# A change to a kernel

A Trainium2 kernel in raw Bass. Each change is traced through the code before it is run; then its result is given, and at the end why.

## The inputs

From the reference program:

~~~python
D_MODEL = 1024
BATCH = 1
SEQ = 512
DEPTH = 2
DEC_BATCH = 8
DEC_SEQ = 1
PAST_LEN = 2048
PAGE_SIZE = 128
N_A_LAYERS = DEPTH // 2
N_B_LAYERS = DEPTH - N_A_LAYERS
HEAD_DIM = 64
D_MEM = D_MODEL // 4
N_MEM_HEADS = D_MEM // HEAD_DIM
N_MEM_TOK = 256
D_RNN = D_MODEL - D_MEM
N_LRU_BLOCKS = D_RNN // HEAD_DIM
LRU_BLOCK = D_RNN // N_LRU_BLOCKS
CONV_W = 4
LRU_C = 8.0
N_HEADS = D_RNN // HEAD_DIM
N_KV_GROUPS = 4
HEADS_PER_GROUP = N_HEADS // N_KV_GROUPS
CMP_LEN = 32
CMP_STRIDE = 16
CMP_HID = 2 * HEAD_DIM
SEL_LEN = 64
N_SEL = 16
WINDOW = 512
N_BUCKETS = 32
MAX_DISTANCE = 1024
N_GROUPS = 4
EXPERTS_PER_GROUP = 8
N_EXPERTS = N_GROUPS * EXPERTS_PER_GROUP
D_EXPERT = 128
TOP_K_IN_GROUP = 2
ALPHA = (2 * DEPTH) ** 0.25
BETA = (8 * DEPTH) ** -0.25
Q_BLOCK = 128
LN_EPS = 1e-5
NEG = -1e30
FORCE = 1e9
SCALE = HEAD_DIM ** -0.5
D_IN_A = 2 * D_RNN + D_MEM
D_IN_B = N_HEADS * HEAD_DIM + 3 * N_HEADS + D_MEM
D_KV_SHARED = 3 * 2 * N_KV_GROUPS * HEAD_DIM
~~~

The reference program's inputs, by name, type and shape:

~~~text
x_prompt: float32 [1, 512, 1024]
x_sample: float32 [8, 1, 1024]
mem_prompt: float32 [1, 256, 1024]
cache_cmp_kv: float32 [160, 128, 2, 4, 64]
cache_slc_kv: float32 [160, 128, 2, 4, 64]
cache_win_kv: float32 [8, 512, 2, 4, 64]
cache_mem_kv: float32 [2, 8, 256, 2, 4, 64]
state_lru_h: float32 [1, 8, 768]
state_conv: float32 [1, 8, 3, 768]
page_table: int32 [8, 16]
w_in_a: float32 [1, 1024, 1792]
conv_w: float32 [1, 4, 768]
conv_b: float32 [1, 768]
w_rg: float32 [1, 12, 64, 64]
b_rg: float32 [1, 768]
w_ig: float32 [1, 12, 64, 64]
b_ig: float32 [1, 768]
lru_lambda: float32 [1, 768]
w_in_b: float32 [1, 1024, 1060]
w_kv_shared: float32 [1024, 1536]
cmp_pe: float32 [2, 32, 64]
cmp_w1: float32 [2, 2048, 128]
cmp_b1: float32 [2, 128]
cmp_w2: float32 [2, 128, 64]
rel_bias: float32 [32, 12]
w_mem_kv: float32 [2, 1024, 512]
w_out: float32 [2, 1024, 1024]
ln1_g: float32 [2, 1024]
ln1_b: float32 [2, 1024]
ln2_g: float32 [2, 1024]
ln2_b: float32 [2, 1024]
w_router_g: float32 [2, 1024, 4]
b_router_g: float32 [2, 4]
w_router_e: float32 [2, 1024, 32]
b_router_e: float32 [2, 32]
w_exp_gate: float32 [2, 32, 1024, 128]
w_exp_up: float32 [2, 32, 1024, 128]
w_exp_down: float32 [2, 32, 128, 1024]
~~~

## The kernel

This version passes the check below. Parts that the changes do not touch are left out, as marked.

~~~python
import math
from contextlib import ExitStack
import numpy as np
import concourse.bass as bass
from concourse import mybir
F32 = mybir.dt.float32
I32 = mybir.dt.int32
ALU = mybir.AluOpType
ACT = mybir.ActivationFunctionType
AX = mybir.AxisListType
P = 128
D = 1024
KT = D // P
T = 512
B = 8
TOK = T + B
HALF = TOK // 2
QT = T // P
RT = 104
NRT = TOK // RT
HD = 64
GRP = 4
HPG = 3
NH = GRP * HPG
# ... lines 25 to 28 left out
NCP = 31
NREL = NCP + 8 * (QT - 1)
# ... lines 31 to 35 left out
EPG = 8
MEM = 256
ALPHA = 4 ** 0.25
SCALE = 0.125
# ... lines 40 to 42 left out
ROWS = B * NH
# ... lines 44 to 47 left out
C_KV = C_MOE0 + 3 * UNITS
# ... lines 49 to 57 left out
for _name, _w in [("ln1g", 16), ("ln1b", 16), ("ln2g", 16), ("ln2b", 16), ("cb", 6), ("cw", 24), ("brg", 6),
                  ("big", 6), ("lam", 6), ("b1", 2), ("pe", 32), ("valid", 1), ("h0", 48), ("st", 144)]:
    PK[_name] = (_n, _n + _w)
    _n += _w
NPK = _n
# ... lines 63 to 81 stand in the diff
def build(nc, dr):
    ctx = ExitStack()
    with ctx:
        def sb(name, shape, dt=F32):
            return ctx.enter_context(nc.sbuf_tensor("sb_" + name, shape, dt))
        def sem(name):
            return ctx.enter_context(nc.semaphore(name))
        ring = sb("ring", [P, RING, D])
        X = sb("X", [P, KT, TOK])
        R = sb("R", [P, KT, TOK])
        MIX = sb("MIX", [P, KT, TOK])
        compK = sb("compK", [P, B, 2, P])
        compV = sb("compV", [P, B, 256])
        memK = sb("memK", [P, 2, 2, MEM])
        memV = sb("memV", [P, 2, 2, 256])
# ... lines 97 to 99 left out
        ident = sb("ident", [P, P])
# ... lines 101 to 107 left out
        pages = sb("pages", [1, P], I32)
        b1e = sb("b1e", [P, 2])
        slot_i = sb("slot_i", [P, NRT], I32)
# ... lines 111 to 117 stand in the diff
        arena = sb("arena", [P, AR])
        PS = ctx.enter_context(nc.psum_tensor("PS", [P, 8, 512], F32))
        def ar(off, *dims):
            n = int(np.prod(dims))
            assert off + n <= AR, (off, dims)
            v = arena[:, off:off + n]
            if len(dims) == 1:
                return v
            names = "abcde"[:len(dims)]
            pat = f"p ({' '.join(names)}) -> p {' '.join(names)}"
            return v.rearrange(pat, **{names[i]: dims[i] for i in range(1, len(dims))})
        def pcol(name, i, n=1):
            a = PK[name][0] + i
            return pk[:, a:a + n]
# ... lines 132 to 139 left out
        rrow = Mf[0:NH, 2100:2740]
        cmpB = ar(22500, NREL, NH)
# ... lines 142 to 148 left out
        qT = ar(0, 6, TOK)
        mq1 = ar(3120, 2, TOK)
        KT_ = {"slc": ar(4160, 2, TOK), "win": ar(5200, 2, TOK)}
        VT_ = {"slc": ar(6240, 5, 256), "win": ar(7520, 5, 256)}
        kcT = ar(8800, 2, NCP)
        vcp = ar(8864, 256)
        gates = ar(9120, 5, 36)
# ... lines 156 to 171 left out
        vrow_parts = [(0, 0, B, Mf[0:1, 0:2048]), (1, 0, 6, Mf[0:1, 2048:3584]), (1, 6, B, Mf[0:1, 3640:4152])]
        def vrow(i, b):
            for part, b0, b1, v in vrow_parts:
# ... lines 175 to 184 stand in the diff
        sg = [ar(P * i, P) for i in range(2)]
        hidm = [ar(256 + P * i, P) for i in range(2)]
# ... lines 187 to 221 left out
        w1_in = sem("w1_in")
# ... lines 223 to 226 left out
        lin_act = sem("lin_act")
        lin_dve = sem("lin_dve")
        tab_ready = sem("tab_ready")
        tab_moved = sem("tab_moved")
# ... lines 231 to 243 left out
        at_done = sem("at_done")
        u2_done = sem("u2_done")
        sq_done = sem("sq_done")
        lru_done = sem("lru_done")
        bd_in = sem("bd_in")
# ... lines 249 to 260 stand in the diff
        os_turned = sem("os_turned")
        sv_land = [sem("sv_land0"), sem("sv_land1")]
# ... lines 263 to 269 left out
        ds_t, ds_pt, ds_o, ds_out = sem("ds_turned"), sem("ds_moved"), sem("ds_values"), sem("ds_out")
# ... lines 271 to 315 left out
        stores = sem("stores")
        dve_chain = sem("dve_chain")
        def at_least(eng, s, v):
            if not (isinstance(v, int) and v <= 0):
                eng.wait_ge(s, v)
# ... lines 321 to 328 left out
        both = [(0, HALF), (HALF, HALF)]
        tiles5 = [(i * P, P) for i in range(QT)] + [(T, B)]
        def halves(ap):
            return ap.rearrange("p (h t) -> p h t", h=2)
        FILLS = ([("mem", 0)] * 4 + [("mem", 1)] * 4 + [("slck", b) for b in range(B)] +
                 [("wink", 0), ("wink", 4), ("winv", 0), ("winv", 4)] + [("slcv", b) for b in range(B)])
        F_SLCK, F_WINK, F_WINV, F_SLCV = 8, 16, 18, 20
        def fill_landed(eng, f):
# ... lines 337 to 339 left out
            eng.wait_ge(kv_land[f % 2], sum(256 if FILLS[g][0][:3] == "slc" else 16 for g in range(f % 2, f + 1, 2)))
        mem_half = [Rf[:, 2048 * i:2048 * i + 2048].rearrange("p (b x) -> p b x", b=4) for i in range(2)]
        ring4 = ring[:, 0:4, :].rearrange("p s x -> p (s x)")
# ... lines 343 to 385 stand in the diff
            js = range(8 * half, 8 * half + 8)
            pgs = [eng.value_load(pages[0:1, bass.ds(b * PAGES + j, 1)], min_val=0, max_val=NPOOL - 1) for j in js]
            eng.wait_ge(kv_used, max(f - 1, 8) if f < F_SLCV else {0: 8, 1: F_WINV + 1}.get(f - F_SLCV, f - 1))
# ... lines 389 to 397 left out
        def _(sp):
# ... lines 399 to 471 left out
            for f in range(8, F_SLCV):
                kind, b0 = FILLS[f]
# ... lines 474 to 476 left out
                else:
                    sp.wait_ge(kv_used, max(f - 1, 8))
                    sp.dma_start(buf.rearrange("p (b x) -> p b x", b=4),
                                 dr[kind][b0:b0 + 4].rearrange("b p x -> p b x")).then_inc(landed, 16)
# ... lines 481 to 486 left out
            sp.dma_start(TH, bass.AP(tensor=rows.tensor, offset=rows.offset + 127,
                                     ap=[[NH * 640 - 1, P], [640, NH], [1, T]])).then_inc(th_in, 16)
# ... lines 489 to 491 left out
            sp.wait_ge(os_turned, 1)
            for c in range(C_OUT1, C_MOE1):
                load_chunk(c)
# ... lines 495 to 501 stand in the diff
            pool.dma_start(dr["rd_rows"], dram_rows(dr["rd"].rearrange("(o h) m -> o (h m)", o=1), P)
                           ).then_inc(rd_stored, 16)
            lin_moved(pool, 8)
            pool.dma_start(dr["o_memk"], memK[:]).then_inc(stores, 16)
# ... lines 506 to 511 stand in the diff
            pool.dma_start(dr["o_xr"], xtail[:]).then_inc(stores, 16)
            pool.wait_ge(lru_done, 1)
            pool.dma_start(dr["o_h"], rT[:, :, T - 1:TOK]).then_inc(stores, 16)
# ... lines 515 to 556 left out
        def _(pe):
# ... lines 558 to 654 left out
            def sample_mem(layer):
# ... lines 656 to 673 left out
                for b in range(B):
                    if b % 4 == 0:
                        fill_landed(pe, f + 2 + b // 4)
                    for kt in range(2):
                        for pair in range(2):
                            n = b * 4 + pair * 2
                            mm = pe.matmul(PS[:, 6, n:n + 2],
                                           mem_half[b // 4][:, b % 4, kt * 256 + pair * P:kt * 256 + pair * P + P],
                                           PTM[layer][:, kt, n:n + 2], start=(n == 0 and kt == 0),
# ... lines 683 to 731 stand in the diff
                    for k in range(KT):
# ... lines 733 to 739 left out
            def moe(layer):
# ... lines 741 to 825 left out
                for rt in range(NRT):
# ... lines 827 to 829 left out
                    for k in range(KT):
                        mm = pe.transpose(PS[:, 2 * (rt % 2) + k // 4, (k % 4) * RT:(k % 4) * RT + RT],
                                          rows_tm[rt][0:RT, k * P:k * P + P], ident[0:RT, 0:RT])
                    mm.then_inc(fin_ready, 1)
            pe.wait_ge(gate_sig, 12)
# ... lines 835 to 841 stand in the diff
            norm(0)
# ... lines 843 to 924 left out
            for b in range(B):
# ... lines 926 to 934 left out
                if b % 4 == 3:
# ... lines 936 to 956 stand in the diff
            norm(2)
# ... lines 958 to 960 left out
        def _(act):
            act.dma_start(memT, dr["memT"]).then_inc(mem_in, 16)
            for dst, src in CONSTS:
                act.dma_start(dst, src).then_inc(const_in, 16)
            act.dma_start(w1p, dr["w1p"]).then_inc(w1_in, 16)
# ... lines 966 to 968 left out
            def move(out, in_, scale=1.0):
                return act.activation(out, in_, ACT.Copy, scale=scale)
            for c in range(8):
                bank = unit_ready(c)
# ... lines 973 to 1001 left out
            for c in range(C_INA, C_OUT0):
                bank = unit_ready(c)
                src = PS[:, bank:bank + 2, 0:HALF]
# ... lines 1005 to 1007 left out
                elif n < 12:
                    move(halves(xrT[:, n - 6, :]), src).then_inc(lin_act, 1)
                else:
                    move(halves(mq0[:, n - 12, :]), src, SCALE).then_inc(lin_act, 1)
            for n in range(12):
                act.wait_ge(gmm_done, n + 1)
                b0 = 4 + 2 * (n % 2)
                act.activation(halves((rT, iT)[n // 6][:, n % 6, :]), PS[:, b0:b0 + 2, 0:HALF], ACT.Sigmoid,
                               bias=pcol("brg" if n < 6 else "big", n % 6)).then_inc(gate_sig, 1)
# ... lines 1017 to 1020 left out
            for t in range(RNN):
                act.wait_ge(u2_done, t + 1)
                act.activation(MIX[:, t, :], MIX[:, t, :], ACT.Sqrt, scale=-1.0).then_inc(sq_done, 1)
            def sample_mem(layer):
# ... lines 1025 to 1061 stand in the diff
                    act.activation(MIX[:, :, a:a + m], R[:, :, a:a + m], ACT.Square).then_inc(sqr_ready, 1)
                for hf, (a, m) in enumerate(both):
# ... lines 1064 to 1067 left out
                for k in range(KT):
                    act.activation(X[:, k, :], R[:, k, :], ACT.Identity, bias=pcol(b, 8 * (n // 2) + k),
                                   scale=pcol(g, 8 * (n // 2) + k)).then_inc(x_ready, 1)
            def moe(layer):
                c0, u0, g0 = C_MOE[layer], UNITS * layer, SLOTS * layer
                for n in range(2 * NRT):
                    act.wait_ge(xs_ready, 2 * NRT * layer + n + 1)
                    rt, h = divmod(n, 2)
                    move(rows_tm[rt][0:RT, h * 512:h * 512 + 512], PS[0:RT, n % 4, :]).then_inc(xs_moved, 1)
# ... lines 1077 to 1112 left out
            for n in range(12):
                bank = unit_ready(C_KV + n)
                br, kv, pair = n // 4, (n // 2) % 2, n % 2
                src = PS[:, bank:bank + 2, 0:HALF]
                if br == 0:
                    move(halves(cmpT[:, kv, pair, :]), src).then_inc(lin_act, 1)
                elif kv == 0:
                    move(halves(KT_[("", "slc", "win")[br]][:, pair, :]), src).then_inc(lin_act, 1)
                else:
                    v = VT_[("", "slc", "win")[br]]
                    move(v[:, 0:QT, pair * P:pair * P + P], PS[:, bank, :].rearrange("p (t x) -> p t x", t=QT))
                    move(v[0:B, QT, pair * P:pair * P + P], PS[0:B, bank + 1, 0:P]).then_inc(lin_act, 1)
# ... lines 1125 to 1131 stand in the diff
            act.activation(gates[0:B, QT, :], PS[0:B, bank + 1, 0:36], ACT.Sigmoid).then_inc(lin_act, 1)
            lin_moved(act, lin_index[C_INB + 8] + 1)
            act.dma_start(dr["gd"], gates[0:B, QT, :]).then_inc(g_stored, 16)
            for kv in range(2):
                act.wait_ge(cp_h, kv + 1)
                act.activation(hgp[:, kv].rearrange("p g c -> p (g c)"), PS[:, 4 + 2 * kv, 0:GRP * NCP],
                               ACT.Gelu_apprx_tanh, bias=b1e[:, kv:kv + 1]).then_inc(cp_g, 1)
            act.wait_ge(g_stored, 16)
            act.dma_start(g96[0:ROWS], dr["gd"].rearrange("b (h x) -> (b h) x", x=3)).then_inc(g96_in, 16)
# ... lines 1141 to 1145 left out
            act.activation(Lc[0:ROWS, 0:NC], Lc[0:ROWS, 0:NC], ACT.Exp, bias=st[0:ROWS, 4:5],
                           accum_out=st[0:ROWS, 5:6]).then_inc(dc_exp, 1)
# ... lines 1148 to 1150 left out
            act.activation(L96[0:ROWS, 0:PAST + 1], L96[0:ROWS, 0:PAST + 1], ACT.Exp, bias=st[0:ROWS, 8:9],
                           accum_out=st[0:ROWS, 9:10]).then_inc(ds_exp, 1)
            act.wait_ge(ds_max, 2)
            act.activation(Lw[0:ROWS, 0:T + 1], Lw[0:ROWS, 0:T + 1], ACT.Exp, bias=st[0:ROWS, 12:13],
                           accum_out=st[0:ROWS, 13:14]).then_inc(ds_exp, 1)
# ... lines 1156 to 1160 left out
        def _(dve):
            chain = [0]
            def link(ins):
                chain[0] += 1
                ins.then_inc(dve_chain, 1)
                dve.wait_ge(dve_chain, chain[0])
            dve.memset(onesD[:], 1.0 / D).then_inc(memset_done, 1)
            dve.memset(tabx[32:33, :], NEG).then_inc(memset_done, 1)
            dve.wait_ge(const_in, 16 * len(CONSTS))
            lam = pcol("lam", 0, 6)
            s = [sp8[:, i, :] for i in range(6)]
# ... lines 1172 to 1188 stand in the diff
            link(dve.tensor_scalar(s[3], s[1], 2.0, None, ALU.add))
            link(dve.reciprocal(s[4], s[3]))
# ... lines 1191 to 1240 left out
            def sample_queries(layer):
                z, q = QZM[layer], (mq0, mq1)[layer]
                link(dve.memset(z, 0.0))
                for h2 in range(2):
                    r0 = 64 * h2
                    for pair in range(2):
                        v = z[r0:r0 + 64].rearrange("p (b x) -> p b x", x=68)
                        ins = dve.tensor_copy(v[:, :, pair * 34 + h2:pair * 34 + h2 + 1],
                                              q[r0:r0 + 64, pair, T:TOK].rearrange("p (b o) -> p b o", o=1))
                return ins
            def sample_mem(layer):
# ... lines 1252 to 1262 left out
                for h2 in range(2):
                    r0 = 64 * h2
# ... lines 1265 to 1315 stand in the diff
                    bank = lin_bank(c0 + m)
                    dve.scalar_tensor_tensor(out=halves(R[:, m, :]), in0=halves(X[:, m, :]), scalar=ALPHA,
                                             in1=PS[:, bank:bank + 2, 0:HALF], op0=ALU.mult, op1=ALU.add
# ... lines 1319 to 1490 left out
            for g2 in range(2):
                for odd in range(2):
                    for kv in range(2):
                        ins = dve.tensor_copy(cmpZ[64 * odd:64 * odd + 64, kv, g2:GRP:2, :],
                                              cmpT[64 * g2:64 * g2 + 64, kv, :, odd:T:2])
            ins.then_inc(z_done, 1)
            dve.wait_ge(cp_o, 1)
            dve.tensor_copy(kcT, PS[:, 4, P:P + 2 * NCP].rearrange("p (a c) -> p a c", a=2)).then_inc(cp_done, 1)
            dve.wait_ge(cp_o, 2)
            dve.tensor_copy(vcp[0:NCP], PS[0:NCP, 5, P:P + 256]).then_inc(cp_done, 1)
            lin_moved(dve, lin_index[C_OUT1])
            link(dve.memset(QZ, 0.0))
            for g2 in range(2):
                r0 = 64 * g2
# ... lines 1505 to 1512 stand in the diff
            dve.wait_ge(dc_s, 1)
            r = slice(0, ROWS)
            s1 = lambda i: st[r, i:i + 1]
            link(dve.tensor_tensor(Lc[r, 0:NC], PS[r, 6, 0:NC], bias96[0:ROWS, 31:31 + 16 * (NC - 1) + 1:16], ALU.add))
            dve.tensor_reduce(s1(4), Lc[r, 0:NC], AX.X, ALU.max, negate=True).then_inc(dc_max, 1)
# ... lines 1518 to 1567 left out
            dve.tensor_copy(OS[0:NH].rearrange("p (a x) -> p a x", a=4), PS[0:NH, 0:4, :]).then_inc(os_moved, 1)
            dve.wait_ge(th_in, 16)
# ... lines 1570 to 1586 stand in the diff
            router(1)
# ... lines 1588 to 1594 left out
def one_hot(dist, rows):
    at = np.where(dist < 0, 32, bucket(dist))
# ... lines 1597 to 1622 left out
    for layer in range(2):
# ... lines 1624 to 1637 left out
    valid = (np.arange(P) >= 31).astype(np.float32)[:, None]
# ... lines 1639 to 1696 left out
    dr = {k: nc.dram_tensor(k, list(v.shape), mybir.dt.from_np(v.dtype), kind="ExternalInput").ap()
          for k, v in dram.items()}
# ... lines 1699 to 1706 left out
    mem = np.stack([np.stack([tokens(o["o_memk"][:, layer]),
                              o["o_memv"][:, layer].transpose(1, 0, 2).reshape(MEM, 256)], axis=1)
                    for layer in range(2)]).reshape(2, 1, MEM, 2, 4, HD)
# ... lines 1710 to 1714 left out
    slc, win = rows
# ... lines 1716 to 1723 left out
~~~

## The check

Each version is built for the chip and then run in the instruction-level simulator with its race detector on. The run must end, and the outputs must be finite and agree with the reference within bounds. A version can fail by a data race, a semaphore race, a deadlock, NaN or inf, wrong values, a read of memory that it has not written, or a refusal by the build. The simulator fills memory that was never written with NaN and refuses most reads of bytes that still belong to an earlier tile.

## Change 1, to the kernel above

~~~diff
--- before.py
+++ after.py
@@ -63,19 +63,33 @@
 ROWC = 2 * NSB + EGRP + EPG
 RK_UP, RK_128, RK_8, RK_T4, RK_T5, RK_TOK = 0, 104, 232, 240, 244, 249
 NRK = RK_TOK + NRT
-def attention_jobs():
-    jobs = [(0, qt, "mem", h) for qt in range(QT) for h in range(4)]
+def attention_duos():
+    duos = [(0, qt, "mem", pair, 0) for qt in range(QT) for pair in range(2)]
     for qt in range(QT):
-        for h in range(NH):
-            jobs += [(1, qt, br, h) for br in ("cmp", "slc", "win")]
-        jobs += [(1, qt, "mem", h) for h in range(4)]
-    return jobs
-JOBS = attention_jobs()
-L_JOBS = [range(0, 16), range(16, len(JOBS))]
-VALUE_JOBS = [16 + 18 * b + 12 for b in range(B)]
+        duos += [(1, qt, "nsa", pair, hh) for pair in range(2) for hh in range(HPG)]
+        duos += [(1, qt, "mem", pair, 0) for pair in range(2)]
+    return duos
+DUOS = attention_duos()
+L_DUOS = [range(0, 8), range(8, len(DUOS))]
+VALUE_DUOS = [8 + 3 + 3 * b for b in range(B)]
+S_ORDER = {"nsa": [("slc", 0), ("slc", 1), ("win", 0), ("win", 1), ("cmp", 0), ("cmp", 1)],
+           "mem": [("mem", 0), ("mem", 1)]}
+E_ORDER = {"nsa": [("slc", 0), ("slc", 1), ("win", 0), ("win", 1), ("cmp", 0), ("cmp", 1)],
+           "mem": [("mem", 0), ("mem", 1)]}
+T_ORDER = {"nsa": [("slc", 0), ("slc", 1), ("win", 0), ("win", 1), ("cmp", 0)], "mem": [("mem", 0), ("mem", 1)]}
+A_ORDER = {"nsa": ["slc", "win", "cmp"], "mem": ["mem"]}
+B_ORDER = {"nsa": ["slc", "win"], "mem": ["mem"]}
+def count_through(order, d, what):
+    return sum(len(order[DUOS[i][2]]) for i in range(d)) + order[DUOS[d][2]].index(what) + 1
+def count_all(order, d):
+    return sum(len(order[DUOS[i][2]]) for i in range(d + 1))
 def bcast(ap, at, n):
     dims = [list(x) for x in ap.ap]
     dims.insert(at + 1, [0, n])
+    return bass.AP(tensor=ap.tensor, offset=ap.offset, ap=dims)
+def spread(ap, at, step, n):
+    dims = [list(x) for x in ap.ap]
+    dims.insert(at + 1, [step, n])
     return bass.AP(tensor=ap.tensor, offset=ap.offset, ap=dims)
 def dram_rows(ap, n):
     return bass.AP(tensor=ap.tensor, offset=ap.offset, ap=[[0, n]] + [list(x) for x in ap.ap][1:])
@@ -111,7 +125,7 @@
         tok_i = sb("tok_i", [P, SLOTS], I32)
         place_i = sb("place_i", [1, SLOTS], I32)
         st = sb("st", [P, 64])
-        jst = sb("jst", [P, 4, 8])
+        jst = sb("jst", [P, 4, 3, 6])
         sp8 = sb("sp8", [P, 6, 6])
         xtail = sb("xtail", [P, RNN, 3 + B])
         AR = 23988
@@ -175,10 +189,14 @@
                 if part == i and b0 <= b < b1:
                     return v[:, (b - b0) * 256:(b - b0) * 256 + 256]
         TH = ar(10800, NH, T)
-        Sb = [ar(16944 + 512 * i, T) for i in range(2)]
-        Pb = [ar(17968 + 512 * i, T) for i in range(2)]
-        PTb = [ar(18992 + 512 * i, T) for i in range(2)]
-        mixTM = [ar(20016 + 1024 * i, D) for i in range(2)]
+        compVf = compV[:, :, :].rearrange("p b x -> p (b x)")
+        compKf = compK[:, :, :, :].rearrange("p b a c -> p (b a c)")
+        P_MEM0 = [ar(16944 + 512 * i, 2, MEM) for i in range(3)]
+        PT_MEM0 = ar(18480, 2, MEM)
+        P_ROWS = [v.rearrange("p (x h k) -> p x h k", x=2, h=2) for v in (ar(16944, 2048), ar(18992, 2048), compVf)]
+        PT_ROWS = compKf.rearrange("p (x h k) -> p x h k", x=2, h=2)
+        P_CMP = [ar(9312 + 64 * i, 2, 32) for i in range(3)]
+        PT_CMP = ar(9504, 2, P)
         QZM = [ar(20272, 544), ar(12432, 544)]
         LM = [ar(21296, MEM), ar(17072, MEM)]
         PTM = [ar(21552, 2, MROWS), ar(17328, 2, MROWS)]
@@ -249,12 +267,12 @@
         s_done = sem("s_done")
         max_done = sem("max_done")
         exp_done = sem("exp_done")
+        scaled = sem("scaled")
         pt_ready = sem("pt_ready")
-        pt_done = sem("pt_done")
+        pt_act = sem("pt_act")
+        pt_dve = sem("pt_dve")
         v_done = sem("v_done")
-        o_done = sem("o_done")
-        mt_ready = sem("mt_ready")
-        mt_done = sem("mt_done")
+        o_moved = sem("o_moved")
         kv_land = [sem("kv_land0"), sem("kv_land1")]
         sv_added = sem("sv_added")
         os_moved = sem("os_moved")
@@ -343,43 +361,52 @@
         OS = ring[:, 4:6, :].rearrange("p s x -> p (s x)")
         def kv_buf(f):
             return (ring4, Rf[:, 0:4096])[f % 2] if f >= F_SLCV else (Rf[:, 0:4096], kvb1)[f % 2]
-        def job_tiles(j):
-            layer, qt, br, h = JOBS[j]
-            return {"cmp": 1, "mem": 2}.get(br, qt + 1)
-        def job_nk(j):
-            layer, qt, br, h = JOBS[j]
+        def duo_nk(d, br):
+            layer, qt, kind, pair, hh = DUOS[d]
             return {"cmp": NCP, "mem": MEM}.get(br, (qt + 1) * P)
-        def job_place(j):
-            layer, qt, br, h = JOBS[j]
-            qs = slice(qt * P, qt * P + P)
+        def duo_tiles(d, br):
+            nk = duo_nk(d, br)
+            return [(a, min(P, nk - a)) for a in range(0, nk, P)]
+        def duo_scores(d, br, half):
+            layer, qt, kind, pair, hh = DUOS[d]
+            qs, r0 = slice(qt * P, qt * P + P), 64 * half
             if br == "mem":
-                r0, pair = 64 * (h % 2), h // 2
                 return (mq0, mq1)[layer][r0:r0 + 64, pair, qs], memK[r0:r0 + 64, layer, pair, :]
-            g, hh = divmod(h, HPG)
-            r0, pair = 64 * (g % 2), g // 2
             q = qT[r0:r0 + 64, pair * HPG + hh, qs]
             if br == "cmp":
                 return q, kcT[r0:r0 + 64, pair, :]
-            return q, KT_[br][r0:r0 + 64, pair, 0:job_nk(j)]
-        def job_value(j, kt):
-            layer, qt, br, h = JOBS[j]
-            g = h // HPG
+            return q, KT_[br][r0:r0 + 64, pair, 0:duo_nk(d, br)]
+        def duo_bank(d, br, half):
+            if br == "cmp":
+                return PS[:, 7, 32 * half:32 * half + NCP]
+            return PS[:, {"win": 2}.get(br, 0) + half, 0:duo_nk(d, br)]
+        def duo_probs(d, br, half):
+            if DUOS[d][0] == 0:
+                return P_MEM0[d % 3][:, half, :]
+            if br == "cmp":
+                return P_CMP[d % 3][:, half, 0:NCP]
+            return P_ROWS[d % 3][:, 1 if br == "win" else 0, half, 0:duo_nk(d, br)]
+        def duo_turned(d, br, half):
+            if DUOS[d][0] == 0:
+                return PT_MEM0[:, half, :]
+            if br == "cmp":
+                return PT_CMP[:, half, :]
+            return PT_ROWS[:, 1 if br == "win" else 0, half, :]
+        def duo_value(d, br, half, kt):
+            layer, qt, kind, pair, hh = DUOS[d]
+            a = 128 * pair + 64 * half
             if br == "mem":
-                return memV[:, layer, kt, h * 64:h * 64 + 64]
+                return memV[:, layer, kt, a:a + 64]
             if br == "cmp":
-                return vcp[0:NCP, g * 64:g * 64 + 64]
-            return VT_[br][:, kt, g * 64:g * 64 + 64]
-        def job_column(j):
-            layer, qt, br, h = JOBS[j]
-            if br == "mem":
-                return (0 if layer == 0 else 768) + h * 64
-            g, hh = divmod(h, HPG)
-            return ((g // 2) * HPG + hh) * P + 64 * (g % 2)
-        def last_job(layer, qt):
-            return max(j for j in L_JOBS[layer] if JOBS[j][1] == qt)
-        LASTS = {last_job(layer, qt): (layer, qt) for layer in range(2) for qt in range(QT)}
-        def turns_before(layer, qt):
-            return QT + 2 * qt if layer else qt
+                return vcp[0:NCP, a:a + 64]
+            return VT_[br][:, kt, a:a + 64]
+        def duo_head(d, half):
+            layer, qt, kind, pair, hh = DUOS[d]
+            return (2 * pair + half) * HPG + hh
+        def duo_col(d, br, half):
+            return half if br == "mem" else 3 * half + ("cmp", "slc", "win").index(br)
+        def duo_out(d):
+            return PS[:, 6, 0:128]
         def half_fill(eng, f, half):
             kind, b = FILLS[f]
             buf = kv_buf(f).rearrange("p (j x) -> p j x", j=PAGES)
@@ -495,7 +522,6 @@
             moe_loads(1)
         @block.gpsimd
         def _(pool):
-            pool.dma_start(dr["o_winold"], dr["winnat"][:, 1:, :]).then_inc(stores, 16)
             pool.wait_ge(tab_moved, 1)
             pool.dma_start(dr["rd"], rrow).then_inc(rd_stored, 16)
             pool.wait_ge(rd_stored, 16)
@@ -506,6 +532,8 @@
             pool.dma_start(dr["o_memv"], memV[:]).then_inc(stores, 16)
             pool.wait_ge(const_in, 16 * len(CONSTS))
             pool.dma_start(dr["o_st"], pcol("st", 0, 144)).then_inc(stores, 16)
+            pool.wait_ge(w1_in, 16)
+            pool.dma_start(dr["o_winold"], dr["winnat"][:, 1:, :]).then_inc(stores, 16)
             pool.wait_ge(tab_ready, 4)
             pool.dma_start(wbd, dr["wbd"]).then_inc(bd_in, 16)
             pool.wait_ge(conv_done, RNN)
@@ -683,49 +711,80 @@
                                            stop=(b == 7 and kt == 1), skip_group_check=True)
                     if b % 4 == 3:
                         mm.then_inc(kv_used, 1)
-            def job_s(j):
-                at_least(pe, exp_done, j - 1)
-                q, k = job_place(j)
-                pe.matmul(PS[:, j % 2, 0:job_nk(j)], q, k, start=True, stop=True).then_inc(s_done, 1)
-            def job_t(j):
-                pe.wait_ge(exp_done, j + 1)
-                at_least(pe, pt_done, j - 1)
-                for kt in range(job_tiles(j)):
-                    n = min(P, job_nk(j) - kt * P)
-                    mm = pe.transpose(PS[0:n, 2 + j % 2, kt * P:kt * P + P], Pb[j % 2][:, kt * P:kt * P + n], ident[:])
+            def duo_s(d, br, half):
+                if d >= 1 and DUOS[d - 1][2] == "mem":
+                    pe.wait_ge(exp_done, count_all(E_ORDER, d - 1))
+                elif d >= 1:
+                    held = {"mem": ("slc", half), "cmp": ("cmp", 1)}.get(br, (br, half))
+                    pe.wait_ge(max_done, count_through(E_ORDER, d - 1, held))
+                q, k = duo_scores(d, br, half)
+                pe.matmul(duo_bank(d, br, half), q, k, start=True, stop=True).then_inc(s_done, 1)
+            def duo_t(d, br, half):
+                pe.wait_ge(scaled, count_through(E_ORDER, d, (br, half)))
+                if half == 0:
+                    at_least(pe, pt_act, count_through(A_ORDER, d, br) - 1)
+                else:
+                    at_least(pe, pt_dve, count_through(B_ORDER, d, br) - 1)
+                for i, (a, n) in enumerate(duo_tiles(d, br)):
+                    mm = pe.transpose(PS[0:n, 4 + half, a:a + P], duo_probs(d, br, half)[:, a:a + n], ident[:])
+                if br == "cmp":
+                    pe.wait_ge(scaled, count_through(E_ORDER, d, ("cmp", 1)))
+                    mm = pe.transpose(PS[0:NCP, 4, P:2 * P], duo_probs(d, br, 1), ident[:])
                 mm.then_inc(pt_ready, 1)
-            def job_v(j):
-                pe.wait_ge(pt_done, j + 1)
-                at_least(pe, o_done, j - 1)
-                last = job_tiles(j) - 1
-                for kt in range(last + 1):
-                    n = min(P, job_nk(j) - kt * P)
-                    mm = pe.matmul(PS[:, 4 + j % 2, 0:64], PTb[j % 2][0:n, kt * P:kt * P + P], job_value(j, kt),
-                                   start=(kt == 0), stop=(kt == last))
-                mm.then_inc(v_done, 1)
-            def mix_t(layer, qt):
-                pe.wait_ge(o_done, last_job(layer, qt) + 1)
-                for h in range(1 + layer):
-                    at_least(pe, mt_done, turns_before(layer, qt) + h)
-                    for t in range(4 if layer else 2):
-                        mm = pe.transpose(PS[:, 6, t * P:t * P + P],
-                                          mixTM[qt % 2][:, (4 * h + t) * P:(4 * h + t) * P + P], ident[:])
-                    mm.then_inc(mt_ready, 1)
+            def duo_v(d, br, first=False, last=False):
+                pe.wait_ge(pt_act, count_through(A_ORDER, d, br))
+                if br != "cmp":
+                    pe.wait_ge(pt_dve, count_through(B_ORDER, d, br))
+                if first:
+                    at_least(pe, o_moved, d)
+                tiles = duo_tiles(d, br)
+                for kt, (a, n) in enumerate(tiles):
+                    for half in range(2):
+                        r0 = 64 * half
+                        mm = pe.matmul(duo_out(d)[r0:r0 + 64], duo_value(d, br, half, kt),
+                                       duo_turned(d, br, half)[0:n, a:a + P], start=(first and kt == 0),
+                                       stop=(last and kt == len(tiles) - 1))
+                if last:
+                    mm.then_inc(v_done, 1)
+            def duo_step(d, ds, selected_values):
+                old, new = d - 2, d + 1
+                olds = DUOS[old][2] if old in ds else None
+                news = DUOS[new][2] if new in ds else None
+                if olds:
+                    br = "slc" if olds == "nsa" else "mem"
+                    duo_t(old, br, 0)
+                    if selected_values:
+                        at_least(pe, sv_added, sum(v < d for v in VALUE_DUOS))
+                        if d == VALUE_DUOS[-1] + 2:
+                            pe.wait_ge(ds_out, 1)
+                    duo_t(old, br, 1)
+                if news == "mem":
+                    duo_s(new, "mem", 0)
+                    duo_s(new, "mem", 1)
+                elif news:
+                    duo_s(new, "slc", 0)
+                    duo_s(new, "slc", 1)
+                if olds == "nsa":
+                    duo_t(old, "win", 0)
+                    duo_t(old, "win", 1)
+                    duo_v(old, "slc", first=True)
+                elif olds:
+                    duo_v(old, "mem", first=True, last=True)
+                if news == "nsa":
+                    for br, half in S_ORDER["nsa"][2:]:
+                        duo_s(new, br, half)
+                if olds == "nsa":
+                    duo_t(old, "cmp", 0)
+                    duo_v(old, "win")
+                    duo_v(old, "cmp", last=True)
+                if selected_values and d in VALUE_DUOS:
+                    selected_values(VALUE_DUOS.index(d))
+                if selected_values and d == VALUE_DUOS[-1] + 1:
+                    turn_samples()
             def prompt_attention(layer, selected_values=None):
-                js = L_JOBS[layer]
-                for j in range(js.start, js.stop + 4):
-                    if selected_values and j in VALUE_JOBS:
-                        selected_values(VALUE_JOBS.index(j))
-                    if selected_values and j == VALUE_JOBS[-1] + 8:
-                        turn_samples()
-                    if j in js:
-                        job_s(j)
-                    if j - 1 in js:
-                        job_t(j - 1)
-                    if j - 2 in js:
-                        job_v(j - 2)
-                    if j - 4 in js and j - 4 in LASTS:
-                        mix_t(*LASTS[j - 4])
+                ds = L_DUOS[layer]
+                for d in range(ds.start - 1, ds.stop + 2):
+                    duo_step(d, ds, selected_values)
             def norm(n):
                 pe.wait_ge(*((acc_done, 2 * NRT * (n // 2 + 1)) if n % 2 else (lin_dve, KT * (n // 2 + 1))))
                 for hf, (a, m) in enumerate(both):
@@ -835,7 +894,7 @@
             sample_mem(0)
             pe.wait_ge(dm_out, 1)
             prompt_attention(0)
-            pe.wait_ge(mt_done, QT)
+            pe.wait_ge(o_moved, L_DUOS[0].stop)
             pe.wait_ge(lru_done, 1)
             for c in range(C_OUT0, C_MOE0):
                 fm_unit(c, MIX, both)
@@ -936,21 +995,20 @@
                     mm.then_inc(kv_used, 1)
             def selected_values(b):
                 fill_landed(pe, F_SLCV + b)
-                at_least(pe, sv_added, b - 1)
                 v = kv_buf(F_SLCV + b).rearrange("p (j x) -> p j x", j=PAGES)
-                out = PS[0:NH, 7, (b % 2) * 256:(b % 2) * 256 + 256]
+                out = PS[0:NH, 5, 0:256]
                 for t in range(PAGES):
                     mm = values(out, PTs[:, t], v[:, t, :], b, start=(t == 0), stop=(t == PAGES - 1))
                 mm.then_inc(kv_used, 1)
             def turn_samples():
                 pe.wait_ge(sv_added, B)
                 for n in range(2 * B):
-                    mm = pe.matmul(PS[:, 7, n * NH:n * NH + NH], OS[0:NH, n * P:n * P + P], ident[0:NH, 0:NH],
+                    mm = pe.matmul(PS[:, 5, n * NH:n * NH + NH], OS[0:NH, n * P:n * P + P], ident[0:NH, 0:NH],
                                    start=True, stop=True)
                 mm.then_inc(os_turned, 1)
             pe.wait_ge(os_moved, 1)
             prompt_attention(1, selected_values)
-            pe.wait_ge(mt_done, 3 * QT)
+            pe.wait_ge(o_moved, L_DUOS[1].stop)
             pe.wait_ge(ds_out, 1)
             for c in range(C_OUT1, C_MOE1):
                 fm_unit(c, MIX, both)
@@ -1025,37 +1083,52 @@
                 act.wait_ge(dm_max, 1 + layer)
                 act.activation(LM[layer][0:MROWS], PS[0:MROWS, 7, 0:MEM], ACT.Exp, bias=st[0:MROWS, 0:1],
                                accum_out=st[0:MROWS, 1:2]).then_inc(dm_exp, 1)
-            def job_exp(j):
-                act.wait_ge(max_done, j + 1)
-                at_least(act, pt_ready, j - 1)
-                nk = job_nk(j)
-                src = PS[:, j % 2, 0:nk] if JOBS[j][2] == "mem" else Sb[j % 2][:, 0:nk]
-                act.activation(Pb[j % 2][:, 0:nk], src, ACT.Exp, bias=jst[:, j % 4, 1:2],
-                               accum_out=jst[:, j % 4, 2:3]).then_inc(exp_done, 1)
-            def job_pt(j):
-                act.wait_ge(pt_ready, j + 1)
-                at_least(act, v_done, j - 1)
-                n, w = min(P, job_nk(j)), P * job_tiles(j)
-                move(PTb[j % 2][0:n, 0:w], PS[0:n, 2 + j % 2, 0:w]).then_inc(pt_done, 1)
-            def mix_move(layer, qt):
-                qs = slice(qt * P, qt * P + P)
-                if layer == 0:
-                    act.wait_ge(mt_ready, qt + 1)
-                    move(MIX[:, 6:8, qs], PS[:, 6, 0:MEM].rearrange("p (t x) -> p t x", t=2)).then_inc(mt_done, 1)
+            def duo_exp(d, br, half):
+                order = E_ORDER[DUOS[d][2]]
+                n = count_through(E_ORDER, d, (br, half))
+                act.wait_ge(max_done, n)
+                c = duo_col(d, br, half)
+                src = duo_bank(d, br, half) if br == "mem" else duo_probs(d, br, half)
+                act.activation(duo_probs(d, br, half), src, ACT.Exp, scale=1.0 if br == "mem" else -1.0,
+                               bias=jst[:, d % 4, 0, c:c + 1], accum_out=jst[:, d % 4, 1, c:c + 1]
+                               ).then_inc(exp_done, 1)
+            def duo_turned_act(d, br):
+                act.wait_ge(pt_ready, count_through(T_ORDER, d, (br, 0)))
+                at_least(act, v_done, d)
+                if br == "cmp":
+                    move(PT_CMP[0:NCP], PS[0:NCP, 4, 0:2 * P].rearrange("p (h q) -> p h q", h=2)).then_inc(pt_act, 1)
                 else:
-                    for i in range(2):
-                        act.wait_ge(mt_ready, turns_before(layer, qt) + i + 1)
-                        move(MIX[:, 4 * i:4 * i + 4, qs], PS[:, 6, :].rearrange("p (t x) -> p t x", t=4)
-                             ).then_inc(mt_done, 1)
+                    nk = duo_nk(d, br)
+                    move(duo_turned(d, br, 0)[:, 0:nk], PS[:, 4, 0:nk]).then_inc(pt_act, 1)
+            def duo_move(d):
+                layer, qt, kind, pair, hh = DUOS[d]
+                act.wait_ge(v_done, d + 1)
+                m = 6 + pair if kind == "mem" else pair * HPG + hh
+                move(MIX[:, m, qt * P:qt * P + P], duo_out(d)).then_inc(o_moved, 1)
             def prompt_attention(layer):
-                js = L_JOBS[layer]
-                for j in range(js.start, js.stop + 4):
-                    if j in js:
-                        job_exp(j)
-                    if j - 1 in js:
-                        job_pt(j - 1)
-                    if j - 4 in js and j - 4 in LASTS:
-                        mix_move(*LASTS[j - 4])
+                ds = L_DUOS[layer]
+                for d in range(ds.start, ds.stop + 3):
+                    kind = DUOS[d][2] if d in ds else None
+                    olds = DUOS[d - 2][2] if d - 2 in ds else None
+                    if kind:
+                        duo_exp(d, *E_ORDER[kind][0])
+                    if d - 3 in ds:
+                        duo_move(d - 3)
+                    if olds:
+                        duo_turned_act(d - 2, A_ORDER[olds][0])
+                    if kind:
+                        duo_exp(d, *E_ORDER[kind][1])
+                    if kind == "nsa":
+                        duo_exp(d, "win", 0)
+                    if olds == "nsa":
+                        duo_turned_act(d - 2, "win")
+                    if kind == "nsa":
+                        duo_exp(d, "win", 1)
+                        duo_exp(d, "cmp", 0)
+                    if olds == "nsa":
+                        duo_turned_act(d - 2, "cmp")
+                    if kind == "nsa":
+                        duo_exp(d, "cmp", 1)
             def norm(n):
                 for hf, (a, m) in enumerate(both):
                     act.wait_ge(xm_ready, 2 * n + hf + 1)
@@ -1125,7 +1198,7 @@
             for n in range(8):
                 bank = unit_ready(C_INB + n)
                 dst = qT[:, n, :] if n < 6 else mq1[:, n - 6, :]
-                move(halves(dst), PS[:, bank:bank + 2, 0:HALF], SCALE).then_inc(lin_act, 1)
+                move(halves(dst), PS[:, bank:bank + 2, 0:HALF], -SCALE if n < 6 else SCALE).then_inc(lin_act, 1)
             bank = unit_ready(C_INB + 8)
             act.activation(gates[:, 0:QT, :], PS[:, bank, :].rearrange("p (t x) -> p t x", t=QT)[:, :, 0:36],
                            ACT.Sigmoid)
@@ -1172,17 +1245,17 @@
             link(dve.tensor_scalar(s[2], lam, -1.0, None, ALU.mult))
             dve.tensor_tensor(s[0], lam, s[2], ALU.max).then_inc(lam_abs, 1)
             dve.wait_ge(tab_ready, 1)
-            dve.tensor_copy(rrow[:, 0:512], PS[0:NH, 4, 0:512])
-            dve.tensor_copy(rrow[:, 512:640], PS[0:NH, 5, 0:128]).then_inc(tab_moved, 1)
+            dve.tensor_scalar(rrow[:, 0:512], PS[0:NH, 4, 0:512], -1.0, None, ALU.mult)
+            dve.tensor_scalar(rrow[:, 512:640], PS[0:NH, 5, 0:128], -1.0, None, ALU.mult).then_inc(tab_moved, 1)
             dve.wait_ge(tab_ready, 2)
             dve.tensor_copy(bias96[0:ROWS, PAST:PAST + 1], PS[0:ROWS, 6, 0:1]).then_inc(tab_moved, 1)
             dve.wait_ge(tab_ready, 3)
             dve.tensor_copy(bias96[0:ROWS, 0:PAST].rearrange("p (a b) -> p a b", a=4), PS[0:ROWS, 0:4, :]
                             ).then_inc(tab_moved, 1)
             dve.wait_ge(tab_ready, 4)
-            dve.tensor_copy(cmpB[:, 0:28].rearrange("p n h -> p (n h)"), PS[:, 0, 0:28 * NH])
-            dve.tensor_copy(cmpB[:, 28:].rearrange("p n h -> p (n h)"), PS[:, 1, 0:(NREL - 28) * NH]
-                            ).then_inc(tab_moved, 1)
+            dve.tensor_scalar(cmpB[:, 0:28].rearrange("p n h -> p (n h)"), PS[:, 0, 0:28 * NH], -1.0, None, ALU.mult)
+            dve.tensor_scalar(cmpB[:, 28:].rearrange("p n h -> p (n h)"), PS[:, 1, 0:(NREL - 28) * NH], -1.0, None,
+                              ALU.mult).then_inc(tab_moved, 1)
             dve.wait_ge(tab_ready, 5)
             dve.tensor_tensor(b1e[:], PS[:, 5, 0:2], pcol("b1", 0, 2), ALU.add).then_inc(tab_moved, 1)
             dve.wait_ge(lam_exp, 1)
@@ -1265,51 +1338,81 @@
                     v = PS[r0:r0 + 64, 6, 0:MROWS].rearrange("p (b a x) -> p a b x", a=2, x=2)
                     ins = dve.tensor_copy(MIX[r0:r0 + 64, 6:8, T:TOK], v[:, :, :, h2])
                 ins.then_inc(dm_out, 1)
-            def job_max(j):
-                layer, qt, br, h = JOBS[j]
-                dve.wait_ge(s_done, j + 1)
-                at_least(dve, exp_done, j - 1)
-                nk, sj = job_nk(j), jst[:, j % 4]
+            def duo_max(d, br, half):
+                layer, qt, kind, pair, hh = DUOS[d]
+                n = count_through(S_ORDER, d, (br, half))
                 if br == "mem":
-                    dve.tensor_reduce(sj[:, 1:2], PS[:, j % 2, 0:nk], AX.X, ALU.max, negate=True).then_inc(max_done, 1)
+                    if half == 0:
+                        dve.wait_ge(s_done, n + 1)
+                        dve.tensor_reduce(jst[:, d % 4, 0, 0:2], PS[:, 0:2, 0:MEM], AX.X, ALU.max, negate=True
+                                          ).then_inc(max_done, 2)
                     return
+                dve.wait_ge(s_done, n)
+                if d - 3 >= L_DUOS[layer].start:
+                    old = DUOS[d - 3][2]
+                    dve.wait_ge(pt_ready, count_all(T_ORDER, d - 3))
+                nk, h, c = duo_nk(d, br), duo_head(d, half), duo_col(d, br, half)
                 bias = cmpB[:, 8 * (QT - 1 - qt):8 * (QT - 1 - qt) + NCP, h] if br == "cmp" else TH[:, h, T - nk:T]
-                link(dve.tensor_tensor_reduce(out=Sb[j % 2][:, 0:nk], in0=PS[:, j % 2, 0:nk], in1=bias, scale=1.0,
-                                              scalar=-3.0e38, op0=ALU.add, op1=ALU.max, accum_out=sj[:, 0:1]))
-                dve.tensor_scalar(sj[:, 1:2], sj[:, 0:1], -1.0, None, ALU.mult).then_inc(max_done, 1)
-            def job_out(j):
-                layer, qt, br, h = JOBS[j]
-                dve.wait_ge(v_done, j + 1)
-                sj = jst[:, j % 4]
-                link(dve.reciprocal(sj[:, 3:4], sj[:, 2:3]))
-                coef = sj[:, 3:4]
-                if br != "mem":
-                    n = 3 * h + ("cmp", "slc", "win").index(br)
-                    coef = sj[:, 4:5]
-                    if br == "cmp" and qt == 0:
-                        link(dve.tensor_scalar(coef, sj[:, 3:4], gates[:, qt, n:n + 1], pcol("valid", 0),
-                                               ALU.mult, ALU.mult))
-                    else:
-                        link(dve.tensor_scalar(coef, sj[:, 3:4], gates[:, qt, n:n + 1], None, ALU.mult))
-                if j == L_JOBS[layer].start or j - 1 in LASTS:
-                    at_least(dve, mt_ready, turns_before(layer, max(qt - 1, 0)))
-                out = mixTM[qt % 2][:, job_column(j):job_column(j) + 64]
-                o = PS[:, 4 + j % 2, 0:64]
-                if br in ("mem", "cmp"):
-                    dve.tensor_scalar(out, o, coef, None, ALU.mult).then_inc(o_done, 1)
-                else:
-                    dve.wait_ge(o_done, j)
-                    dve.scalar_tensor_tensor(out=out, in0=o, scalar=coef, in1=out, op0=ALU.mult, op1=ALU.add
-                                             ).then_inc(o_done, 1)
-            def prompt_attention(layer, add_values=None):
-                js = L_JOBS[layer]
-                for j in range(js.start, js.stop + 2):
-                    if add_values and j - 2 in VALUE_JOBS:
-                        add_values(VALUE_JOBS.index(j - 2))
-                    if j in js:
-                        job_max(j)
-                    if j - 2 in js:
-                        job_out(j - 2)
+                dve.tensor_tensor_reduce(out=duo_probs(d, br, half), in0=duo_bank(d, br, half), in1=bias, scale=1.0,
+                                         scalar=3.0e38, op0=ALU.add, op1=ALU.min, accum_out=jst[:, d % 4, 0, c:c + 1]
+                                         ).then_inc(max_done, 1)
+            def duo_coef(d):
+                layer, qt, kind, pair, hh = DUOS[d]
+                dve.wait_ge(exp_done, count_all(E_ORDER, d))
+                if kind == "mem":
+                    link(dve.reciprocal(jst[:, d % 4, 2, 0:2], jst[:, d % 4, 1, 0:2]))
+                    return
+                link(dve.reciprocal(jst[:, d % 4, 1, :], jst[:, d % 4, 1, :]))
+                h = duo_head(d, 0)
+                coef = jst[:, d % 4, 2, :].rearrange("p (a b) -> p a b", a=2)
+                link(dve.tensor_tensor(coef, jst[:, d % 4, 1, :].rearrange("p (a b) -> p a b", a=2),
+                                       spread(gates[:, qt, 3 * h:3 * h + 3], 0, 9, 2), ALU.mult))
+                if qt == 0:
+                    link(dve.tensor_scalar(jst[:, d % 4, 2, 0:6:3], jst[:, d % 4, 2, 0:6:3], pcol("valid", 0), None,
+                                           ALU.mult))
+            def duo_scale(d, br, half):
+                c = duo_col(d, br, half)
+                v = duo_probs(d, br, half)
+                dve.tensor_scalar(v, v, jst[:, d % 4, 2, c:c + 1], None, ALU.mult).then_inc(scaled, 1)
+            def duo_turned_dve(d, br):
+                dve.wait_ge(pt_ready, count_through(T_ORDER, d, (br, 1)))
+                at_least(dve, v_done, d)
+                nk = duo_nk(d, br)
+                dve.tensor_copy(duo_turned(d, br, 1)[:, 0:nk], PS[:, 5, 0:nk]).then_inc(pt_dve, 1)
+            def prompt_attention(layer, add_values=None, move_samples=None):
+                ds = L_DUOS[layer]
+                for d in range(ds.start, ds.stop + 2):
+                    kind = DUOS[d][2] if d in ds else None
+                    mids = DUOS[d - 1][2] if d - 1 in ds else None
+                    olds = DUOS[d - 2][2] if d - 2 in ds else None
+                    if add_values and d - 1 in VALUE_DUOS:
+                        add_values(VALUE_DUOS.index(d - 1))
+                    if move_samples and d - 2 == VALUE_DUOS[-1]:
+                        move_samples()
+                    if kind:
+                        duo_max(d, *E_ORDER[kind][0])
+                        duo_max(d, *E_ORDER[kind][1])
+                    if olds:
+                        duo_turned_dve(d - 2, B_ORDER[olds][0])
+                    if mids:
+                        duo_coef(d - 1)
+                        duo_scale(d - 1, *E_ORDER[mids][0])
+                        duo_scale(d - 1, *E_ORDER[mids][1])
+                    if kind == "nsa":
+                        duo_max(d, "win", 0)
+                    if olds == "nsa":
+                        duo_turned_dve(d - 2, "win")
+                    if kind == "nsa":
+                        duo_max(d, "win", 1)
+                    if mids == "nsa":
+                        duo_scale(d - 1, "win", 0)
+                        duo_scale(d - 1, "win", 1)
+                    if kind == "nsa":
+                        duo_max(d, "cmp", 0)
+                        duo_max(d, "cmp", 1)
+                    if mids == "nsa":
+                        duo_scale(d - 1, "cmp", 0)
+                        duo_scale(d - 1, "cmp", 1)
             def out_units(c0):
                 for m in range(KT):
                     dve.wait_ge(w_used, c0 + m + 1)
@@ -1505,8 +1608,9 @@
                 v = QZ[r0:r0 + 64].rearrange("p (b x) -> p b x", x=204)
                 for pair in range(2):
                     a = pair * 102 + g2 * HPG
-                    dve.tensor_copy(v[:, :, a:a + HPG],
-                                    qT[r0:r0 + 64, pair * HPG:pair * HPG + HPG, T:TOK].rearrange("p h b -> p b h"))
+                    dve.tensor_scalar(v[:, :, a:a + HPG],
+                                      qT[r0:r0 + 64, pair * HPG:pair * HPG + HPG, T:TOK].rearrange("p h b -> p b h"),
+                                      -1.0, None, ALU.mult)
             sample_queries(1).then_inc(qz_done, 1)
             dve.wait_ge(stores, 16 * 13)
             sample_mem(1)
@@ -1570,17 +1674,18 @@
             def add_values(b):
                 dve.wait_ge(kv_used, F_SLCV + b + 1)
                 o = OS[0:NH, b * 256:b * 256 + 256]
-                dve.tensor_tensor(o, o, PS[0:NH, 7, (b % 2) * 256:(b % 2) * 256 + 256], ALU.add).then_inc(sv_added, 1)
-            prompt_attention(1, add_values)
-            dve.wait_ge(os_turned, 1)
-            for g2 in range(2):
-                r0 = 64 * g2
-                v = PS[r0:r0 + 64, 7, 0:2 * ROWS].rearrange("p (b a r) -> p a b r", a=2, r=NH)
-                for pair in range(2):
-                    a = pair * 6 + g2 * HPG
-                    ins = dve.tensor_copy(MIX[r0:r0 + 64, pair * HPG:pair * HPG + HPG, T:TOK],
-                                          v[:, pair, :, a:a + HPG].rearrange("p b h -> p h b"))
-            ins.then_inc(ds_out, 1)
+                dve.tensor_tensor(o, o, PS[0:NH, 5, 0:256], ALU.add).then_inc(sv_added, 1)
+            def move_samples():
+                dve.wait_ge(os_turned, 1)
+                for g2 in range(2):
+                    r0 = 64 * g2
+                    v = PS[r0:r0 + 64, 5, 0:2 * ROWS].rearrange("p (b a r) -> p a b r", a=2, r=NH)
+                    for pair in range(2):
+                        a = pair * 6 + g2 * HPG
+                        ins = dve.tensor_copy(MIX[r0:r0 + 64, pair * HPG:pair * HPG + HPG, T:TOK],
+                                              v[:, pair, :, a:a + HPG].rearrange("p b h -> p h b"))
+                ins.then_inc(ds_out, 1)
+            prompt_attention(1, add_values, move_samples)
             out_units(C_OUT1)
             norm(2)
             dve.wait_ge(x_ready, 3 * KT)
~~~

### Trace

**1. Hunks.**
- `JOBS` becomes `DUOS` (8 mem duos for layer 0, 32 for layer 1); order tables, counters, `spread`.
- `jst` becomes [P,4,3,6].
- New buffers: `P_MEM0`, `PT_MEM0`, `P_ROWS` (arena 16944, arena 18992, `compV`), `PT_ROWS` (`compK`), `P_CMP`, `PT_CMP`.
- New semaphores `scaled`, `pt_act`, `pt_dve`, `o_moved`.
- Helpers: slc/mem scores in banks 0/1, win 2/3, cmp 7, transposes 4/5, output 6.
- The `o_winold` store moves behind `w1_in`.
- The PE, ACT and DVE pipelines are rewritten; sample values move from bank 7 to bank 5.
- `qT`, `rrow` and `cmpB` are negated, `QZ` is negated back, max becomes min.

**2. Bank 7: does the cmp half 1 matmul overlap a read of half 0?** `duo_bank` returns `PS[:, 7, 32 * half:32 * half + NCP]`: columns 0–30 and 32–62 of one bank, all 128 partitions.
- Duo 8 is the first nsa duo. `count_all(S_ORDER, 7)` = 16, so slc gives `s_done` 17, 18, win 19, 20, cmp0 21, cmp1 22.
- PE step d=7 has old=5 outside `ds`, new=8. It issues all six `duo_s` back to back. Duo 7 is mem, so each waits only `exp_done` ≥ 16, met in layer 0.
- DVE `duo_max(8, "cmp", 0)` waits `s_done` ≥ 21, then `tensor_tensor_reduce` reads bank 7 columns 0–30. Neither it nor any earlier DVE instruction waits for `s_done` 22.
- Earlier DVE waits in step 8: `s_done` 17–20 only; `mids` and `olds` are None, and 8−3 < 8 skips `pt_ready`.
- The PE's cmp1 matmul (increment 22) waits on nothing from this DVE read.

So the PE write of columns 32–62 and the DVE read of columns 0–30 are unordered in the same bank and quadrants. The Trainium skill, "PSUM — Partial Sum Buffer", states that two engines on one bank and quadrant at once collide even at disjoint columns, and that guards must go by bank, not address. The mem branch does guard both halves (`dve.wait_ge(s_done, n + 1)`); the cmp branch, where the halves share a bank, does not.

**3. The same access on later trips.** Duo 9: counts 23–28. PE step 8 waits `max_done` ≥ `count_through(E_ORDER, 8, ("cmp", 1))` = 22 before both cmp matmuls, which closes the previous duo's reads. DVE step 9 reads cmp0 after `s_done` ≥ 27; the `exp_done` wait concerns an older duo. From step 10, `duo_turned_dve(d-2, "win")` waits on transposes issued in PE step d, after cmp1 of duo d in step d−1, which would order it for those trips. For duos 8 and 9 no such wait stands before the read: in step 9 `olds` is duo 7, outside `ds`. The gap is certain for duos 8 and 9. After a mem duo (duo 16: olds 14 is mem) `duo_turned_dve(14, "mem")` waits a step-16 transpose, later than step 15's matmuls, so it is closed.

**4. Score banks across duos.** Layer 0: `duo_s(1, "mem", 0)` waits `exp_done` ≥ 2, both ACT reads of banks 0/1 by duo 0; ACT waited `max_done` 1 and 2, raised together by `then_inc(max_done, 2)` after the reduce. For nsa→mem (13→14), `held` = ("slc", half) waits the DVE read of bank `half`. For win of duo 16, the last read of banks 2/3 was duo 13; `exp_done` through duo 15 implies all earlier DVE maxima by counts. These close.

**5. Is `max_done` or `scaled` ambiguous?** Only DVE increments both, in program order. For mem half 0, ACT waits n=1 while the count jumps 0→2. One increment meets it. `pt_ready` comes from PE only, and MATMULs complete in order per the Trainium skill, "TensorE: Matmul & The Clock Gate". No second incrementer appears.

**6. Banks 4 and 5.** `duo_t(d, br, 0)` waits `pt_act` ≥ count−1, the previous move out of bank 4; cmp puts both halves in bank 4 with one `pt_ready` after both transposes, so ACT reads only when both are done. Bank 5: `duo_t(…,1)` waits `pt_dve` count−1. `selected_values` at d=11 follows `duo_v(9, "win")`, which waited `pt_dve` for duo 9's win copy. Step 12 waits `sv_added` ≥ 1 before transposing into bank 5. At d=14, olds 12 is nsa, same pattern; d=17 has olds 15 mem, and `duo_v(15, "mem")` waited `pt_dve`. Last value d=32; `turn_samples` at 33 waits `sv_added` 8; step 34 waits `ds_out` 1, which DVE gives at the top of its step 34. Ordered.

**7. Bank 6.** `duo_v` halves write partitions 0–63 and 64–127, different quadrants, each with `start` on its own first matmul; `first` waits `o_moved` ≥ d, the move of duo d−1. ACT `duo_move` waits `v_done` d+1. Correct accumulation: slc starts, win and cmp add.

**8. Deadlock?** Steady step d: PE needs `scaled` for d−2 (DVE step d−1), `o_moved` ≥ d−2 (ACT step d, second item, needing `v_done` d−2 from PE step d−1). PE `duo_s(d+1, slc)` needs DVE step d's first maxima, which need `pt_ready` through d−3 (PE step d−1). DVE `duo_turned_dve(d-2, "win")` needs PE's win transposes, needing `pt_act` for slc, which ACT does after `duo_exp(d, slc, 0)`. PE cmp scores need DVE cmp1 of step d, which precedes nothing PE-later it depends on. Tail: ACT runs to `stop+2` and moves duo `stop−1`. No cycle is found.

**9. SBUF probability buffers.** For an nsa duo the `P_ROWS[d % 3]` rewrite waits `pt_ready` through d−3. In layer 0 ACT writes `P_MEM0[d % 3]` directly; `s_done` of duo d (PE step d−1) follows `duo_t(d-3)` in the same step, and the chain through `max_done` orders it. `PT_*` writes wait `v_done` ≥ d. `jst[d % 4]` reuse: row 0 rewrite at d follows `exp_done` through d−4 seen in `duo_coef`. `P_CMP` 9312–9503 lies above `gates` (ends 9300). `P_ROWS[1]` spans 18992–21039, below `cmpB` 22500. Whether `compK` and `compV` are finished with, and `LM[1]`/`PTM[1]` at 17072 and 17328, depends on lines left out.

**10. Signs.** −q·k − bias, min gives −max; Exp with scale −1 and bias −max gives exp(s − max). Masked NEG becomes +1e30, then −1e30. `spread` step 9 reaches head h+3's gates, columns cmp, slc, win matching `duo_col`. `bias96` is unnegated and `QZ` restored. Whether `rrow` has other readers depends on lines left out.

**11. Moved store.** `stores` keeps the same total; ACT raises `w1_in` early, so Pool does not stall for ever.

**12. Weighing.** Counts, banks 4–6 and signs close. The open item is step 2: for duos 8 and 9 the DVE read of bank 7 after `s_done` 21 (27) has no ordering against the cmp1 matmul in the same bank. The overlap is by bank, not by byte, so it counts only as a bank conflict, and the earlier DVE work may separate the two in time. The forecast is a PSUM bank race at the start of layer-1 attention, with a pass the main alternative.

Verdict before the run: it fails with a data race (chance of passing: 36 in 100).

### Result

The version failed with a data race.

~~~text
PsumBankConflict: PSUM bank conflict (core 0): PE WRITE(PS) and the earlier PE WRITE(PS) both use PSUM bank 7, partitions 0-31, and nothing orders them: the earlier instruction is PE instruction #2737 and engine PE is only synchronized with PE instructions through #2732. PSUM collision: two Tensor Engine matmuls from different row tiles (stationary operands at SBUF partitions 0 and 64, tiling mode 64x128) write the same PSUM bank quadrant (partitions 0-127 and 0-127) without ordering. The PE array runs different row tiles of one tiling mode concurrently; on trn2 this is NRT error 1004 (PSUM_COLLISION) at 4 or more fp32 columns per matmul and silently wrong sums at 1-2 columns.
Prior Instruction I-10128 :  PE Matmult wait:S[exp_done]>=16 out=[dt.float32@PS_set+3584:[[4096, 128], [1, 31]]] in=[dt.float32@sb_arena_set+8800:[[23988, 64], [1, 31]], dt.float32@sb_arena_set:[[23988, 64], [1, 128]]] start_tensor_calc=True stop_tensor_calc=True tile_size=(64, 128) tile_position=(0, 0)  update:S[s_done]++1
Current Instruction I-10130 :  PE Matmult wait:S[exp_done]>=16 out=[dt.float32@PS_set+3616:[[4096, 128], [1, 31]]] in=[dt.float32@sb_arena_set+1544032:[[23988, 64], [1, 31]], dt.float32@sb_arena_set+1535232:[[23988, 64], [1, 128]]] start_tensor_calc=True stop_tensor_calc=True tile_size=(64, 128) tile_position=(64, 0)  update:S[s_done]++1
~~~

## Trying a fix

Step 2 found the DVE half of this shared bank: `tensor_tensor_reduce` against the cmp half 1 matmul. The message names its PE half: I-10128 (row tile 0, PS+3584) and I-10130 (row tile 64, PS+3616) both write bank 7, on partitions 0-127, with only `exp_done` >= 16 waited. `duo_bank` puts both cmp halves there, while their `qT` and `kcT` operands start at partitions 0 and 64, and PE issue order does not order different row tiles of one tiling mode. A repair can make half 1 wait for half 0's `s_done` and hold the DVE read of half 0 until half 1 has landed. No bank is spare: 0 to 6 hold scores, transposes and outputs. Waiting on `max_done` of cmp 0 instead would deadlock, since DVE reaches that maximum only after a later PE step. The slc, win and mem halves use separate banks, and the `duo_v` matmuls share one row tile.

~~~diff
--- before.py
+++ after.py
@@ -718,4 +718,6 @@
                     held = {"mem": ("slc", half), "cmp": ("cmp", 1)}.get(br, (br, half))
                     pe.wait_ge(max_done, count_through(E_ORDER, d - 1, held))
+                if br == "cmp" and half == 1:
+                    pe.wait_ge(s_done, count_through(S_ORDER, d, ("cmp", 0)))
                 q, k = duo_scores(d, br, half)
                 pe.matmul(duo_bank(d, br, half), q, k, start=True, stop=True).then_inc(s_done, 1)
@@ -1348,5 +1350,5 @@
                                           ).then_inc(max_done, 2)
                     return
-                dve.wait_ge(s_done, n)
+                dve.wait_ge(s_done, n + 1 if br == "cmp" and half == 0 else n)
                 if d - 3 >= L_DUOS[layer].start:
                     old = DUOS[d - 3][2]
~~~

For duo 8 the second cmp matmul now waits for `s_done` 21, and DVE reads half 0 only after 22, so bank 7 has one user at a time. The next duo's cmp 0 already waits for `max_done` of the earlier cmp 1. Both new waits count matmuls that need nothing later from the waiter, so no deadlock follows. The remaining risk is a fault further into layer 1, likely in the reuse of `compK`, `compV` or bank 5, which the first stop hid. Chance of passing: 69 in 100.

The patched version passed the check.

The run confirms that the PE wait on `s_done` and the DVE wait for `n + 1` together leave bank 7 clean; neither hunk ran alone, and the patched version was not run on a chip. It cures the fault, giving up the overlap of the two cmp matmuls and of the half 0 read. The forecast's "already waits for `max_done`" fails after a mem duo, as for duo 16: there the wait is for `exp_done`.

## Why change 1 failed

The rule that decides is in the message and in the Trainium skill, "PSUM — Partial Sum Buffer": different row tiles may not write one bank at the same time, and software must order them. Before the change each score matmul had bank `j % 2`, and `job_s` waited `exp_done` ≥ j−1, so the last user of that bank was finished. A chip would be harmed: the same page reports error 1004 at four or more fp32 columns per matmul, and these write 31.

The trace in hindsight. Right outcome by a wrong pair: step 2 found bank 7 and duo 8 but blamed the DVE read against the cmp1 matmul, never testing the two matmuls against each other. The gap it named is real by the code, though it was not run separately; the patched version closes it too, since DVE reads half 0 only after half 1 has landed.

Step 3 holds for the pair it tests: from duo 10 on, `duo_turned_dve` waits for a transpose that the PE issues after that duo's cmp1 matmul, or `olds` being mem gives the same order, so the DVE read is open only for duos 8 and 9. It too leaves the two matmuls untested against each other. Its counts 23–28 stand.

Step 12's doubt, "counts only as a bank conflict", is settled: the checker reports bank conflicts. Steps 9 and 10 rested partly on left-out lines.

To carry over. When two matmuls of one tiling mode take operands from different row tiles, such as partition bases 0 and 64, and their outputs share a PSUM bank and a 32-partition quadrant, check that the second waits for the first one's completion increment or for an event that follows it, or that an explicit drain stands between them; PE queue order does not separate row tiles of one tiling mode.
